# A change to a kernel

A Trainium2 kernel in Tile. Each change is traced through the code before it is run; then its result is given, and at the end why.

## The inputs

From the reference program:

~~~python
D_MODEL = 1024
BATCH = 1
SEQ = 1024
DEPTH = 2
DEC_BATCH = 8
DEC_SEQ = 16
PAST_LEN = 512
CHUNK = 64
Q_BLOCK = 128
N_MEM = 256
MLA_HEADS = 4
MLA_NOPE = 128
MLA_ROPE = 64
MLA_V = 128
MLA_Q_RANK = 384
MLA_KV_RANK = 256
MLA_WIDTH = MLA_HEADS * MLA_V
FOX_HEADS = 4
FOX_DIM = 64
FOX_WIDTH = FOX_HEADS * FOX_DIM
MEM_HEADS = 4
MEM_DIM = 64
MEM_WIDTH = MEM_HEADS * MEM_DIM
D_MIX = MLA_WIDTH + FOX_WIDTH + MEM_WIDTH
ROPE_THETA = 10000.0
NORM_EPS = 1e-6
NEG_INF = -1e30
MLA_SCALE = (MLA_NOPE + MLA_ROPE) ** -0.5
FOX_SCALE = FOX_DIM ** -0.5
MEM_SCALE = MEM_DIM ** -0.5
DEEPNORM_ALPHA = (2 * DEPTH) ** 0.25
DEEPNORM_BETA = (8 * DEPTH) ** -0.25
IN_SPLITS = (MLA_Q_RANK, MLA_KV_RANK, MLA_ROPE, MLA_WIDTH,
             FOX_WIDTH, FOX_WIDTH, FOX_WIDTH, FOX_HEADS, FOX_WIDTH,
             MEM_WIDTH, MEM_WIDTH)
D_IN = sum(IN_SPLITS)
kernel_name = 'hybrid_mla_fox_mem_streaming_step'
_drawn_inputs = setup_inputs
def setup_inputs(seed: int = 0) -> dict:
    key = jax.random.key(seed)
    ks = jax.random.split(key, 24)
    f32 = jnp.float32
    nrm = lambda k, shape: jax.random.normal(k, shape, dtype=f32)
    return {
        'x_prompt': nrm(ks[0], (BATCH, SEQ, D_MODEL)),
        'x_sample': nrm(ks[1], (DEC_BATCH, DEC_SEQ, D_MODEL)),
        'cache_mla_latent': nrm(ks[2], (DEPTH, DEC_BATCH, PAST_LEN, MLA_KV_RANK)),
        'cache_mla_krope': nrm(ks[3], (DEPTH, DEC_BATCH, PAST_LEN, MLA_ROPE)),
        'cache_fox_k': nrm(ks[4], (DEPTH, DEC_BATCH, PAST_LEN, FOX_HEADS, FOX_DIM)),
        'cache_fox_v': nrm(ks[5], (DEPTH, DEC_BATCH, PAST_LEN, FOX_HEADS, FOX_DIM)),
        'cache_fox_logf': jax.nn.log_sigmoid(3.0 + nrm(ks[6], (DEPTH, DEC_BATCH, PAST_LEN, FOX_HEADS))),
        'cache_mem_k': nrm(ks[7], (DEPTH, DEC_BATCH, N_MEM, MEM_HEADS, MEM_DIM)),
        'cache_mem_v': nrm(ks[8], (DEPTH, DEC_BATCH, N_MEM, MEM_HEADS, MEM_DIM)),
        'mem_prompt': nrm(ks[9], (BATCH, N_MEM, D_MODEL)),
        'w_in': nrm(ks[10], (DEPTH, D_MODEL, D_IN)) * D_MODEL ** -0.5,
        'b_fox_f': 3.0 + 0.5 * nrm(ks[11], (DEPTH, FOX_HEADS)),
        'mla_q_norm': 1.0 + 0.01 * nrm(ks[12], (DEPTH, MLA_Q_RANK)),
        'mla_kv_norm': 1.0 + 0.01 * nrm(ks[13], (DEPTH, MLA_KV_RANK)),
        'w_uq': nrm(ks[14], (DEPTH, MLA_Q_RANK, MLA_HEADS * (MLA_NOPE + MLA_ROPE))) * MLA_Q_RANK ** -0.5,
        'w_ukv': nrm(ks[15], (DEPTH, MLA_KV_RANK, MLA_HEADS * (MLA_NOPE + MLA_V))) * MLA_KV_RANK ** -0.5,
        'w_mem_kv': nrm(ks[16], (DEPTH, D_MODEL, 2 * MEM_WIDTH)) * D_MODEL ** -0.5,
        'w_out': nrm(ks[17], (DEPTH, D_MIX, D_MODEL)) * (D_MIX ** -0.5 * DEEPNORM_BETA),
        'ln_g': 1.0 + 0.01 * nrm(ks[18], (DEPTH, D_MODEL)),
        'ln_b': 0.01 * nrm(ks[19], (DEPTH, D_MODEL)),
    }
def setup_inputs(seed=0):
    import zlib
    import numpy as np
    out = dict(_drawn_inputs(seed))
    spreads = {}
    factors = {'cache_mla_latent': 3.771,
     'cache_mla_krope': 7.307,
     'cache_fox_k': 2.768,
     'cache_fox_logf': 8.0,
     'cache_mem_k': 4.762,
     'cache_mem_v': 3.72,
     'mla_q_norm': 8.0,
     'mla_kv_norm': 5.693,
     'w_uq': 2.893,
     'ln_g': 4.092,
     'ln_b': 4.099}
    for name, (base, spread) in spreads.items():
        noise = np.random.default_rng([zlib.crc32(name.encode()), seed]).standard_normal(out[name].shape)
        drawn = base * np.exp(spread * noise) if base else spread * noise
        out[name] = __import__('jax').numpy.asarray(drawn.astype(out[name].dtype))
    for name, factor in factors.items():
        out[name] = (out[name] * factor).astype(out[name].dtype)
    return out
~~~

## The kernel

This version passes the check below. Parts that the changes do not touch are left out, as marked.

~~~python
from contextlib import ExitStack
import numpy as np
import concourse.bass as bass
import concourse.tile as tile
from concourse import mybir
from concourse._compat import with_exitstack
F32 = mybir.dt.float32
F32R = mybir.dt.float32r
AF = mybir.ActivationFunctionType
ALU = mybir.AluOpType
AX = mybir.AxisListType.X
P = 128
D = 1024
L = 2
NT = 8
NB = 8
TS = 16
PAST = 512
NMEM = 256
RQ = 384
RKV = 256
EPS = 1e-6
MLA_SCALE = float((128 + 64) ** -0.5)
S64 = 0.125
ALPHA = float((2 * L) ** 0.25)
BIG = 1e30
C_Q, C_KV, C_KR, C_GM = 0, 384, 640, 704
C_FQ, C_FK, C_FV, C_FL, C_GF = 1216, 1472, 1728, 1984, 1988
C_MQ, C_GE = 2244, 2500
EARLY, LRW = 612, 306
U_SLOTS = 25
W_SLOTS = 9
EM = (4,6,8)
PD = 1
X_SLOTS = 10
P_SLOTS = 5
T_SLOTS = 2
ETAIL = 2
NXD = 2
PER = 4
PERF = 1
BGF = True
PERL = 2
PERQ = 2
PERT = 8
GE0 = 4
ZPER = 1
ST_BUFS = 4
XST_BUFS = 4
G_BUFS = 2
TH_BUFS = 3
SPR_BUFS = 3
QV_BUFS = 2
LAGM = 1
LAGF = 1
LAGA = 1
KVF = True
MEMBG = False
PERM = 1
QLN = 1
QLR = 4
PERR = 0
GTF = 0
WM0 = 2
WG1 = 1
WMQ = 2
QPO = True
RPOOL = (1, 3, 5, 7)
PRE = 9
JF = (2,3,1,0)
JA = (0,2,1,3)
TURN = (3,7)
class Enc:
    def __init__(self, tc, ctx, ins, outs):
# ... lines 75 to 78 left out
        pool = lambda name, bufs, **kw: ctx.enter_context(tc.tile_pool(name=name, bufs=bufs, **kw))
        self.cst = pool("cst", 1)
        self.up = pool("up", U_SLOTS)
        self.wp = pool("wp", W_SLOTS)
        self.xp = pool("xp", X_SLOTS)
        self.sp = pool("sp", 2)
        self.dr = pool("dr", 1, space=bass.MemoryType.DRAM)
        self.ps_s = pool("ps_s", 3, space=bass.MemoryType.PSUM)
        self.ps_x = pool("ps_x", 2, space=bass.MemoryType.PSUM)
        self.ps_t = pool("ps_t", 2, space=bass.MemoryType.PSUM)
# ... lines 89 to 94 left out
    def nm(self, s):
        self.n += 1
        return f"{s}_{self.n}"
    def u(self, shape, dt=F32, name="u"):
        return self.up.tile(shape, dt, tag="u", name=self.nm(name))
    def w(self, shape, dt=F32, name="w"):
        return self.wp.tile(shape, dt, tag="w", name=self.nm(name))
    def x(self, shape, dt=F32, name="x"):
        return self.xp.tile(shape, dt, tag="x", name=self.nm(name))
    def pw(self, shape, dt=F32, name="pw"):
        return self.sp.tile(shape, dt, tag="pw", bufs=P_SLOTS, name=self.nm(name))
    def ptw(self):
        return self.sp.tile([P, 2, 512], F32R, tag="ptw", bufs=T_SLOTS, name=self.nm("ptw"))
    def st(self, shape, dt=F32, name="st"):
        return self.sp.tile(shape, dt, tag="st", bufs=ST_BUFS, name=self.nm(name))
    def xst(self, shape, dt=F32, name="xst"):
        return self.sp.tile(shape, dt, tag="xst", bufs=XST_BUFS, name=self.nm(name))
    def g(self, shape, dt=F32, name="g"):
        return self.sp.tile(shape, dt, tag="g", bufs=G_BUFS, name=self.nm(name))
    def th(self, shape, dt=F32, name="th"):
        return self.sp.tile(shape, dt, tag="th", bufs=TH_BUFS, name=self.nm(name))
    def col(self, w=1, name="col"):
        return self.sp.tile([P, w], F32, tag=f"col{w}", bufs=4, name=self.nm(name))
    def xcol(self, w=1, name="xcol"):
        return self.sp.tile([P, w], F32, tag=f"xcol{w}", bufs=4, name=self.nm(name))
    def pss(self):
        return self.ps_s.tile([P, 512], F32, tag="s", name=self.nm("pss"))
    def pst(self):
        return self.ps_t.tile([P, 512], F32, tag="t", name=self.nm("pst"))
    def pso(self):
        return self.ps_o.tile([P, 256], F32, tag="o", name=self.nm("pso"))
    def psx(self):
        return self.ps_x.tile([P, 512], F32, tag="x", name=self.nm("psx"))
    def psj(self):
        return self.psw()[:, 0:256]
    def psw(self):
        return self.pss() if self.bg else self.psx()
    def load(self, dst, src):
        self.nc.sync.dma_start(dst, src)
    def store(self, dst, src):
        self.nc.sync.dma_start(dst, src)
    def f(self, ap):
        return ap.bitcast(F32)
    def split(self, hi, lo, ps, scale=None):
        nc = self.nc
        if scale is None:
            nc.scalar.copy(hi, ps)
            nc.vector.tensor_tensor(lo, ps, self.f(hi), op=ALU.subtract)
        else:
            nc.scalar.activation(hi, ps, AF.Copy if isinstance(scale, float) else AF.Identity, scale=scale)
            nc.vector.scalar_tensor_tensor(lo, ps, scale, self.f(hi), op0=ALU.mult, op1=ALU.subtract)
    def wsplit(self, hi, lo, raw):
        self.nc.scalar.copy(hi, raw)
        self.wn += 1
        dve = self.wdve if self.wdve < 2 else self.wn % 2
        (self.nc.vector if dve else self.nc.gpsimd).tensor_tensor(lo, raw, self.f(hi), op=ALU.subtract)
    def mm3(self, ps, pairs, first=True, last=True):
        n = len(pairs)
        for x, ((ah, al), (bh, bl)) in enumerate(pairs):
            self.nc.tensor.matmul(ps, ah, bh, start=first and x == 0, stop=False)
            self.nc.tensor.matmul(ps, ah, bl, start=False, stop=False)
            self.nc.tensor.matmul(ps, al, bh, start=False, stop=last and x == n - 1)
    def mm(self, ps, lhsT, rhs, start=True, stop=True):
        self.nc.tensor.matmul(ps, lhsT, rhs, start=start, stop=stop)
    def tr(self, out, in_):
        k = in_.shape[0]
        self.nc.tensor.transpose(out, in_, self.ident[:k, :k])
    def consts(self):
        nc, i = self.nc, self.i
        c = lambda shape, name: self.cst.tile(shape, F32, name=name)
        self.ident = c([P, P], "ident")
        self.load(self.ident, i["k_ident"])
        self.tri = c([P, P], "tri")
        self.ones = c([P, P], "ones")
        nc.gpsimd.memset(self.ones, 1.0)
        self.mhalf = c([P, 1], "mhalf")
        nc.gpsimd.memset(self.mhalf, -0.5)
        self.cos = c([P, 9, 32], "cos")
        self.sin = c([P, 9, 32], "sin")
    def late_consts(self):
        self.load(self.tri, self.i["k_tri"])
        self.load(self.cos, self.i["k_cos"])
        self.load(self.sin, self.i["k_sin"])
    def xpair(self, tiles, banks=None):
        out = []
        for kh in range(2):
            hi = self.u([P, 4, 256], F32R, "xh")
            lo = self.u([P, 4, 256], F32R, "xl")
            for kk in range(2):
                ps = (banks or [self.pst])[kk % len(banks or "1")]()
                v = ps.rearrange("p (k t) -> p k t", k=2)
                for a in range(2):
                    for b in range(2):
                        k = kh * 4 + kk * 2 + a
                        self.tr(v[:, a, b * P:(b + 1) * P], tiles[b][:, k * P:(k + 1) * P])
                self.split(hi[:, kk * 2:kk * 2 + 2, :], lo[:, kk * 2:kk * 2 + 2, :], v)
            out.append((hi, lo))
        return out
    def xsample(self, t):
        hi = self.u([P, 8, P], F32R, "xsh")
        lo = self.u([P, 8, P], F32R, "xsl")
        for kk in range(2):
            ps = self.pst()
            v = ps.rearrange("p (k t) -> p k t", k=4)
            for a in range(4):
                k = kk * 4 + a
                self.tr(v[:, a, :], t[:, k * P:(k + 1) * P])
            self.split(hi[:, kk * 4:kk * 4 + 4, :], lo[:, kk * 4:kk * 4 + 4, :], v)
        return hi, lo
    def xtok(self, X, i, k):
        if i == 8:
            return tuple(t[:, k, :] for t in X[4])
        return tuple(t[:, k % 4, (i % 2) * P:(i % 2 + 1) * P] for t in X[i // 2][k // 4])
    def wprep(self, src, parts):
        out = []
        n = sum(p[1] for p in parts)
        kn = 4 if n > P else 8
        for k0 in range(0, 8, kn):
            shape = [P, kn, n if n <= P or n > 256 else 256]
            raw = self.w(shape, name="raw")
            d0 = 0
            for c0, wd in parts:
                self.load(raw[:, :, d0:d0 + wd],
                          src[k0 * P:(k0 + kn) * P, c0:c0 + wd].rearrange("(k p) n -> p k n", p=P))
                d0 += wd
            hi = self.w(shape, F32R, "wh")
            lo = self.w(shape, F32R, "wl")
            self.wsplit(hi[:, :, :n], lo[:, :, :n], raw[:, :, :n])
            out += [(hi[:, k], lo[:, k]) for k in range(kn)]
        return out
    def tokproj(self, ps, X, i, W, n):
        self.mm3(ps[:, :n], [(self.xtok(X, i, k), tuple(t[:, :n] for t in W[k])) for k in range(8)])
    def featproj(self, ps, X, j, W, f):
        self.mm3(ps, [(tuple(t[:, f * P:(f + 1) * P] for t in W[k]),
                       tuple(t[:, k % 4, :] for t in X[j][k // 4])) for k in range(8)])
    def mem_prep(self, l):
        nc = self.nc
        M = []
        tiles = []
# ... lines 234 to 237 left out
        M = []
        for k in range(4):
            hi, lo = self.x([P, 2, 256], F32R, "mxh"), self.x([P, 2, 256], F32R, "mxl")
            v = (self.pss if k % 2 else self.pst)().rearrange("p (k t) -> p k t", k=2)
            for a in range(2):
                for b in range(2):
                    self.tr(v[:, a, b * P:(b + 1) * P], tiles[b][:, (2 * k + a) * P:(2 * k + a + 1) * P])
            self.split(hi, lo, v)
            M.append((hi, lo))
        yield
        def proj(ps, t, W):
            self.mm3(ps, [(tuple(m[:, k % 2, t * P:(t + 1) * P] for m in M[k // 2]), W[k])
                          for k in range(8)])
        KH = [self.x([P, 2, 256], F32R, "mkh") for _ in range(2)]
        KL = self.x([P, 2, 256], F32R, "mkl")
        V = [self.x([P, 4, P], F32R, "mv") for _ in range(2)]
        W = self.wprep(self.i["w_mem_kv"][l], [(0, 256)])
        for t in range(2):
            ps = self.psj()
            proj(ps, t, W)
            s = self.sp.tile([P, 4, 2, 64], F32, tag="spr", bufs=SPR_BUFS, name=self.nm("kd"))
            nc.scalar.copy(s, ps.rearrange("p (h d) -> p h d", h=4).unsqueeze(2).broadcast_to([P, 4, 2, 64]))
            self.store(self.o["p_mem_k"][l, 0, t * P:(t + 1) * P], s[:, :, 0, :])
            pt = self.pst()
            v = pt.rearrange("p (h t) -> p h t", h=4)
            for h in range(4):
                self.tr(v[:, h, :], s[:, h].rearrange("p a d -> p (a d)"))
            kc = slice(t * P, (t + 1) * P)
            for e in range(2):
                r = slice(e * 64, e * 64 + 64)
                nc.scalar.copy(KH[e][:, :, kc], v[:, e::2, :])
                nc.vector.tensor_tensor(KL[r, :, kc], v[r, e::2, :], self.f(KH[e][r, :, kc]), op=ALU.subtract)
        yield
        W = self.wprep(self.i["w_mem_kv"][l], [(256, 256)])
        for t in range(2):
            ps = self.psj()
            proj(ps, t, W)
            s = self.st([P, 256])
            nc.scalar.copy(s, ps)
            self.store(self.o["p_mem_v"][l, 0, t * P:(t + 1) * P], s.rearrange("p (h d) -> p h d", h=4))
            v = s.rearrange("p (h d) -> p h d", h=4)
            nc.vector.tensor_copy(V[t][:, :, 0:64], v)
            nc.gpsimd.tensor_tensor(V[t][:, :, 64:128], v, self.f(V[t][:, :, 0:64]), op=ALU.subtract)
        self.mkv = KH, KL, V
        yield
    def qproj(self, X, W, f, q, scale):
        nc = self.nc
        for j in range(4):
            ps = self.psj()
            self.featproj(ps, X, j, W, f)
            c = slice(j * 256, (j + 1) * 256)
            for e in range(2):
                a, b = slice(e * 64, e * 64 + 64), slice(64 - e * 64, 128 - e * 64)
                nc.scalar.activation(q[e][a, c], ps[a, :], AF.Copy, scale=scale)
                nc.vector.scalar_tensor_tensor(q[e][b, c], ps[a, :], scale, self.f(q[e][a, c]), op0=ALU.mult, op1=ALU.subtract)
    def gates(self, l, X, c0, chunks, more=None):
        nc = self.nc
        W = self.wprep(self.i["w_in"][l], [(c0, 256)])
        for j in range(4):
# ... lines 297 to 306 left out
            for f in range(2):
# ... lines 308 to 321 left out
                yield
    def gate(self, c, j, r=slice(0, P)):
        g = self.g([P, 256])
        self.load(g[r], self.gd[c][r, j * 256:(j + 1) * 256])
        return g
    def norm(self, p, sm, col):
        rs = col()
        self.nc.vector.reciprocal(rs, sm)
        self.nc.gpsimd.tensor_scalar(p, p, rs, 1.0, op0=ALU.mult, op1=ALU.mult)
    def xsoft(self, pss, p, n):
        self.soft(pss, p, n, self.xcol, [(0, 512), (512, 640)] if n == 640 else None)
    def cuts(self, n):
        m = n if n <= 512 else (512 if n != 640 else 320)
        return [(0, m)] + ([(m, n)] if m < n else [])
    def soft(self, pss, p, n, col=None, cut=None):
# ... lines 337 to 341 left out
        for x, (a, b) in enumerate(cut):
            nc.vector.tensor_reduce(nmx[:, x:x + 1], pss[x][:, :b - a], axis=AX, op=ALU.max, negate=True)
        if two:
            nc.vector.tensor_tensor(nmx[:, 0:1], nmx[:, 0:1], nmx[:, 1:2], op=ALU.min)
# ... lines 346 to 350 left out
    def soft_bias(self, pss, p, n, col=None):
        nc = self.nc
        col = col or self.col
        nmx, sm = col(2), col()
        cut = [(0, min(n, 512))] + ([(512, n)] if len(pss) == 2 else [])
        for x, (a, b) in enumerate(cut):
            nc.vector.tensor_tensor_reduce(out=p[:, a:b], in0=pss[x][:, :b - a], in1=p[:, a:b], op0=ALU.add, op1=ALU.min, scale=1.0,
                                           scalar=nmx[:, 0:1] if x else 3.0e38, accum_out=nmx[:, x:x + 1])
        nc.scalar.activation(p[:, :n], p[:, :n], AF.Exp, bias=nmx[:, len(cut) - 1:len(cut)], scale=-1.0, accum_out=sm)
        self.norm(p[:, :n], sm, col)
    def pv(self, Ps, nks, mmf):
# ... lines 362 to 364 left out
        for g in range(0, nkb, 2):
# ... lines 366 to 368 left out
            for kb in order[g:g + 2]:
# ... lines 370 to 373 left out
                if both > 1:
                    pieces.append((kb, slice(c, c + w), slice(qs[0] * P, 256), kb == 0, kb == order[-1]))
                else:
                    pieces += [(kb, slice(c + (x - qs[0]) * P, c + (x - qs[0] + 1) * P), slice(x * P, (x + 1) * P),
                                kb == 0, kb == nks[x] - 1) for x in qs]
                c += w
            pt = self.ptw()
            self.split(pt[:, 0, :c], pt[:, 1, :c], ps[:, :c])
            for kb, cs, qc, first, last in pieces:
                mmf(pt, cs, kb, qc, first, last)
    def pv64(self, po, v, pt, cs, qc, first, last, thin):
        h, l = pt[:, 0, cs], pt[:, 1, cs]
        if thin:
            self.mm(po[0:64, qc], v[:, 0:64], h, first, False)
            self.mm(po[0:64, qc], v[:, 64:128], h, False, False)
            self.mm(po[0:64, qc], v[:, 0:64], l, False, last)
        elif first:
            self.mm(po[:, qc], v, h, True, False)
            self.mm(po[0:64, qc], v[:, 0:64], l, False, False)
        else:
            self.mm(po[0:64, qc], v[:, 0:64], l, False, False)
            self.mm(po[:, qc], v, h, False, last)
    def o64(self, ps, c, e, j, thin=False):
        nc = self.nc
        r = slice(e * 64, e * 64 + 64)
        g = self.gate(c, j, r)
        t = self.th([P, 256])
        if thin:
            nc.vector.tensor_tensor(t[r], ps[0:64, :], g[r], op=ALU.mult)
        else:
            nc.scalar.copy(t[64:128, :], ps[64:128, :])
            nc.vector.tensor_tensor(t[0:64, :], ps[0:64, :], t[64:128, :], op=ALU.add)
            nc.vector.tensor_tensor(t[r], t[0:64, :], g[r], op=ALU.mult)
        self.store(self.md[j][r, c, :], t[r])
    def mem_attn(self, q, KV, h):
        nc = self.nc
        KH, KL, V = KV
        e = h % 2
        r = slice(e * 64, e * 64 + 64)
        for j in range(4):
            ps = self.pss()
            pr = self.pw([P, 2, 256], name="pm")
            nmx, sm = self.col(2), self.col(2)
            for x in range(2):
                tk = slice((2 * j + x) * P, (2 * j + x + 1) * P)
                s = ps[:, x * 256:(x + 1) * 256]
                self.mm(s, q[:, tk], KH[e][:, h // 2, :], True, False)
                self.mm(s, q[r, tk], KL[r, h // 2, :], False, True)
            nc.vector.tensor_reduce(nmx, ps.rearrange("p (x k) -> p x k", x=2), axis=AX, op=ALU.max, negate=True)
            for x in range(2):
                nc.scalar.activation(pr[:, x, :], ps[:, x * 256:(x + 1) * 256], AF.Exp, bias=nmx[:, x:x + 1], accum_out=sm[:, x:x + 1])
            rs = self.col(2)
            nc.vector.reciprocal(rs, sm)
            for x in range(2):
                nc.gpsimd.tensor_scalar(pr[:, x, :], pr[:, x, :], rs[:, x:x + 1], 1.0, op0=ALU.mult, op1=ALU.mult)
            def later(j=j, pr=pr):
                po = self.pso()
                def f(pt, cs, kb, qc, first, last):
                    self.pv64(po, V[kb][:, h, :], pt, cs, qc, first, last, False)
                self.pv([pr[:, 0, :], pr[:, 1, :]], (2, 2), f)
                self.o64(po, 6 + h // 2, e, j)
            yield later
    def fox_kv(self, l, X, p):
        nc = self.nc
        more = [(EARLY + 46, 46)] if p else [(C_FL, 4), (EARLY, 46)]
        W = self.wprep(self.i["w_in"][l], [(C_FK + p * P, P), (C_FV + p * P, P)] + more)
        wide = 302 if p else 306
        if p == 0:
            self.early = self.u([P, 9, 96], name="early")
        KH = [self.u([P, 2, 512], F32R, "fkh") for _ in range(2)]
        KL = [self.x([P, 512], F32R, "fkl") for _ in range(2)]
        V = [self.x([P, 2, 2, P], F32R, "fv") for _ in range(4)]
        pt = None
        for i in range(9):
            ps = self.psw()
            self.tokproj(ps, X, i, W, wide)
            nc.scalar.copy(self.early[:, i, p * 50:p * 50 + wide - 256], ps[:, 256:wide])
            kd = self.sp.tile([P, 2, 2, 64], F32, tag="spr", bufs=SPR_BUFS, name=self.nm("kd"))
            pk = ps[:, 0:P].rearrange("p (h d) -> p h d", h=2)
            pv = ps[:, P:256].rearrange("p (h d) -> p h d", h=2)
# ... lines 454 to 469 left out
            v = V[i // 2][:, i % 2]
            nc.vector.tensor_copy(v[:, :, 0:64], s)
            nc.gpsimd.tensor_tensor(v[:, :, 64:128], s, self.f(v[:, :, 0:64]), op=ALU.subtract)
            if i % 2 == 0:
                pt = self.pst()
            pv2 = pt.rearrange("p (h t) -> p h t", h=2)
            for e in range(2):
                self.tr(pv2[:, e, (i % 2) * P:(i % 2 + 1) * P], kd[:, e].rearrange("p a d -> p (a d)"))
            if i % 2 == 1:
                kh = KH[i // 4]
                kc = slice((i // 2 % 2) * 256, (i // 2 % 2) * 256 + 256)
                nc.scalar.copy(kh[:, :, kc], pv2)
                for e in range(2):
                    r = slice(e * 64, e * 64 + 64)
                    nc.vector.tensor_tensor(KL[i // 4][r, kc], pv2[r, e, :], self.f(kh[r, e, kc]), op=ALU.subtract)
            yield
        self.fkv = KH, KL, V
    def fox_attn(self, q, KV, h, ckb, ncq):
        nc = self.nc
        KH, KL, V = KV
        e = h % 2
        r = slice(e * 64, e * 64 + 64)
        for j in JF:
            pr = []
            for x in range(2):
                i = 2 * j + x
                n = (i + 1) * P
                tk = slice(i * P, (i + 1) * P)
                p = self.pw([P, D], name="pf")
                nc.gpsimd.tensor_scalar(p[:, :n], ckb[:, :n], 1.0, ncq[:, h, i:i + 1], op0=ALU.mult, op1=ALU.add)
                nc.gpsimd.affine_select(p[:, n - P:n], p[:, n - P:n], pattern=[[-1, P]], compare_op=ALU.is_ge,
                                        fill=BIG, base=0, channel_multiplier=1)
                pss = []
                for a in range(0, n, 512):
                    b = min(n, a + 512)
                    ps = self.pss()
                    self.mm(ps[:, :b - a], q[:, tk], KH[a // 512][:, e, 0:b - a], True, False)
                    self.mm(ps[:, :b - a], q[r, tk], KL[a // 512][r, 0:b - a], False, True)
                    pss.append(ps)
                self.soft_bias(pss, p, n)
                pr.append(p)
            def later(j=j, pr=pr):
                po = self.pso()
                def f(pt, cs, kb, qc, first, last):
                    self.pv64(po, V[kb // 2][:, kb % 2, e, :], pt, cs, qc, first, last, j == 0)
                self.pv(pr, (2 * j + 1, 2 * j + 2), f)
                self.o64(po, 4 + h // 2, e, j, j == 0)
            yield later
    def forget(self, l):
        nc = self.nc
        bf = self.sp.tile([P, 4], F32, tag="bf", bufs=1, name=self.nm("bf"))
# ... lines 521 to 533 left out
        nc.vector.scalar_tensor_tensor(t, t, 2.0, uu, op0=ALU.add, op1=ALU.mult)
        nc.vector.scalar_tensor_tensor(x, x, 0.0, t, op0=ALU.min, op1=ALU.subtract)
        self.store(self.o["p_logf"][l, 0].rearrange("(i p) h -> p i h", p=P), x[:, 0:8, :])
        self.store(self.o["s_logf"][l].rearrange("b t h -> (b t) h"), x[:, 8, :])
# ... lines 538 to 542 left out
        ps = self.psj()
        v = ps[:, 0:32].rearrange("p (i h) -> p i h", i=8)
        self.mm(v, self.tri, x[:, 0:8, :], True, False)
        self.mm(v, self.ones, ex, False, True)
        cum = self.sp.tile([P, 4, 8], F32, tag="cum", bufs=1, name=self.nm("cum"))
        ncq = self.sp.tile([P, 4, 8], F32, tag="ncq", bufs=1, name=self.nm("ncq"))
# ... lines 549 to 557 left out
    def ckb(self, h):
        t = self.u([P, D], name="ckb")
        self.load(t, self.ckd[h:h + 1, :].partition_broadcast(P))
        return t
    def rope(self, dst, src, i, nh, eng):
        c = self.cos[:, i, :].unsqueeze(1).broadcast_to([P, nh, 32])
        s = self.sin[:, i, :].unsqueeze(1).broadcast_to([P, nh, 32])
        t = [self.sp.tile([P, 4, 32], F32, tag="th", bufs=TH_BUFS, name=self.nm("rt"))[:, :nh, :] for _ in range(2)]
        x1, x2 = src[:, :, 0:32], src[:, :, 32:64]
        eng.tensor_tensor(t[0], x2, s, op=ALU.mult)
        eng.tensor_tensor(t[1], x2, c, op=ALU.mult)
        eng.tensor_tensor(dst[:, :, 0:32], x1, c, op=ALU.mult)
        eng.tensor_tensor(dst[:, :, 32:64], x1, s, op=ALU.mult)
        eng.tensor_tensor(dst[:, :, 0:32], dst[:, :, 0:32], t[0], op=ALU.subtract)
        eng.tensor_tensor(dst[:, :, 32:64], dst[:, :, 32:64], t[1], op=ALU.add)
    def rstd(self, ss, n):
        self.nc.gpsimd.tensor_scalar(ss, ss, 1.0 / n, EPS, op0=ALU.mult, op1=ALU.add)
        self.nc.gpsimd.tensor_tensor(ss, ss, self.mhalf, op=ALU.pow)
    def lowrank(self, l, X):
        nc = self.nc
        o = self.o
        H = [self.u([P, 2, 512], name="h") for _ in range(5)]
# ... lines 580 to 583 left out
        HY = self.u([P, 8, P], name="hy")
# ... lines 585 to 588 left out
        W = self.wprep(self.i["w_in"][l], [(0, LRW)])
# ... lines 590 to 594 left out
        W = self.wprep(self.i["w_in"][l], [(LRW, LRW)])
        qg = self.sp.tile([P, 3], F32, tag="qg", bufs=1, name=self.nm("qg"))
# ... lines 597 to 623 left out
        def turn(src, tl):
            pt = self.pst()
            for a, i in enumerate(tl):
                self.tr(pt[:, a * P:(a + 1) * P], src(i))
            return pt
        cq = lambda c: lambda i: H[i // 2][:, i % 2, c * P:(c + 1) * P]
        krs = lambda i: kr[:, i].rearrange("p a d -> p (a d)")
        CQ, LT = [], []
        for n, i in enumerate(order):
# ... lines 633 to 649 left out
            if g == 0:
                CQ += [(self.u([P, D], F32R, "cqh"), self.u([P, D], F32R, "cql")) for _ in range(3)]
                LT += [(self.u([P, D], F32R, "lth"), self.u([P, D], F32R, "ltl")) for _ in range(2)]
                KRH = self.u([P, D], F32R, "krh")
                KRL = self.u([P, D], F32R, "krl")
            if g == 1:
                self.wq0 = self.wmla("w_uq", l, 0, 3)
            tl = range(g * 4, g * 4 + 4)
            cs = slice(g * 512, g * 512 + 512)
            for c in range(3):
                self.split(CQ[c][0][:, cs], CQ[c][1][:, cs], turn(cq(c), tl), scale=qg[:, c:c + 1])
            for c in range(2):
                lt = (lambda i: H[i // 2][:, i % 2, RQ:512]) if c == 0 else lambda i: HY[:, i, :]
                self.split(LT[c][0][:, cs], LT[c][1][:, cs], turn(lt, tl))
            self.split(KRH[:, cs], KRL[:, cs], turn(krs, tl))
            for a in range(2):
                self.store(o["p_lat"][l, 0, g * 512 + a * 256:g * 512 + a * 256 + 256, 0:P].rearrange("(a p) r -> p a r", p=P),
# ... lines 667 to 671 left out
    def wrope(self, l, t):
        wq = self.i["w_uq"][l].rearrange("(k p) (h c) -> p k h c", p=P, h=4)
        tv = t.rearrange("p k (h c) -> p k h c", h=4)
        for k in range(3):
            self.load(tv[:, k], wq[:, k, :, 128:192])
    def qrope(self, l, CQ):
# ... lines 678 to 683 left out
        QR = [self.u([P, D], F32R, "qr") for _ in range(4)]
        pt = None
        for i in range(8):
# ... lines 687 to 694 left out
            if i % 2 == 1:
                c = slice((i // 2) * 256, (i // 2 + 1) * 256)
                for h in range(4):
                    e, g = h % 2, h // 2
                    a, b = slice(e * 64, e * 64 + 64), slice(64 - e * 64, 128 - e * 64)
                    self.split(QR[h][a, c], QR[h][b, c], v[a, g, :], scale=MLA_SCALE)
                yield
        self.qr = QR
    def qturn(self, ps, i, alloc):
        s = alloc([P, 4, 64], name="qs")
        self.nc.scalar.copy(s, ps.rearrange("p (h c) -> p h c", h=4))
        q = alloc([P, 4, 64], name="qrt")
        self.rope(q, s, i, 4, self.nc.gpsimd if i in RPOOL else self.nc.vector)
        return q
    def s_qrope(self, l, dst):
        w = self.w([P, 3, 256], name="wr")
        self.wrope(l, w)
        ps = self.psj()
# ... lines 713 to 718 left out
        Q = self.pw([64, 4, 2, 64], name="qrs")
# ... lines 720 to 723 left out
    def qput(self, q, h, src, scale=1.0):
        self.nc.scalar.activation(q[:, :, :, h * TS:(h + 1) * TS], src.rearrange("p (a b t) -> p a b t", b=2, t=TS), AF.Copy, scale=scale)
    def qlat(self, l, dst):
        nc = self.nc
        QL = self.pw([P, 2, 4, 2, 64], name="ql")
# ... lines 729 to 752 left out
    def mla_v(self, l, LT, p):
# ... lines 754 to 760 left out
        V = [(self.u([P, 4, 2, P], F32R, "vh"), self.u([P, 4, 2, P], F32R, "vl")) for _ in range(2)]
        for i in range(8):
            ps = self.psj()
            self.mm3(ps, [(tuple(t[:, i * P:(i + 1) * P] for t in LT[c]), (wt[:, 0, c, :], wt[:, 1, c, :])) for c in range(2)])
            self.split(V[i // 4][0][:, i % 4], V[i // 4][1][:, i % 4], ps.rearrange("p (h d) -> p h d", h=2))
        return V
    def wmla(self, src, l, h, k):
        w = self.i[src][l].rearrange("(k p) (h c) -> p k h c", p=P, h=4)
        raw = self.w([P, k, P], name="raw")
        self.load(raw, w[:, :, h, 0:P])
        wt = self.w([P, 2, k, P], F32R, "wqk")
        self.wsplit(wt[:, 0], wt[:, 1], raw)
        return wt
    def mla_x(self, src, l, X, h, alloc, scale=None, wt=None):
        k = len(X)
        wt = self.wmla(src, l, h, k) if wt is None else wt
        T = (alloc([P, D], F32R, "xnh"), alloc([P, D], F32R, "xnl"))
        for c in (slice(0, 512), slice(512, D)):
            ps = self.psw()
            self.mm3(ps, [((wt[:, 0, x, :], wt[:, 1, x, :]), tuple(t[:, c] for t in X[x])) for x in range(k)])
            self.split(T[0][:, c], T[1][:, c], ps, scale=scale)
        return T
    def mla_attn(self, Q, K, QR, KR, V, h):
        nc = self.nc
        e = h % 2
        r = slice(e * 64, e * 64 + 64)
        for j in JA:
            pr = []
            for x in range(2):
                i = 2 * j + x
                n = (i + 1) * P
                tk = slice(i * P, (i + 1) * P)
                pss = []
                for a, b in self.cuts(n):
                    ps = self.pss()
                    s = ps[:, :b - a]
                    self.mm(s, Q[0][:, tk], K[0][:, a:b], True, False)
                    self.mm(s, Q[0][:, tk], K[1][:, a:b], False, False)
                    self.mm(s, Q[1][:, tk], K[0][:, a:b], False, False)
                    self.mm(s, QR[:, tk], KR[0][:, a:b], False, False)
                    self.mm(s, QR[r, tk], KR[1][r, a:b], False, True)
                    if b == n:
                        nc.vector.memset(ps[0:64, n - a - 64:n - a], -BIG)
                    pss.append(ps)
                p = self.pw([P, D], name="pa")
                self.soft(pss, p, n)
                pr.append(p)
            def later(j=j, pr=pr):
                po = self.pso()
                def f(pt, cs, kb, qc, first, last):
                    vh, vl = (t[:, kb % 4, e, :] for t in V[kb // 4])
                    self.mm(po[:, qc], vh, pt[:, 0, cs], first, False)
                    self.mm(po[:, qc], vh, pt[:, 1, cs], False, False)
                    self.mm(po[:, qc], vl, pt[:, 0, cs], False, last)
                self.pv(pr, (2 * j + 1, 2 * j + 2), f)
                g = self.gate(h, j)
                nc.vector.tensor_tensor(g, po, g, op=ALU.mult)
                self.store(self.md[j][:, h, :], g)
            yield later
    def spr(self, dt=F32):
        return self.sp.tile([P, 640], dt, tag="spr", bufs=SPR_BUFS, name=self.nm("spr"))
    def mask(self, kind, p):
        t = self.xst([P, P], name="msk")
        self.load(t, self.i["k_msk"][:, kind, p, :])
        return t
    def s_keys(self, src, x):
        raw = self.x([P, 2, 256], name="kraw")
        self.load(raw, src.rearrange("(a p) d -> p a d", p=P))
        pt = self.psx()
        v = pt.rearrange("p (c t) -> p c t", c=2)
        for c in range(2):
            for a in range(2):
                self.tr(v[:, c, a * P:(a + 1) * P], raw[:, a, c * P:(c + 1) * P])
        kt = self.x([P, 2, 256], name="kT")
        (self.nc.scalar.copy if x else self.nc.vector.tensor_copy)(kt, v)
        return kt
    def s_vals(self, src):
        raw = self.x([P, 2, 256], name="vraw")
        self.load(raw, src.rearrange("(a p) d -> p a d", p=P))
        return raw
    def s_q(self, kind, n, p):
        t = self.sp.tile([P, 3, P], F32, tag="qv", bufs=QV_BUFS, name=self.nm("qv"))
        self.load(t[:, :2], self.qd[kind][:, :2, p])
        if n == 3:
            self.load(t[0:64, 2], self.qd[kind][0:64, 2, p])
            self.load(t[64:128, 2, 64:128], self.qd[kind][0:64, 2, p, 64:128])
        return t
    def s_row(self, b, c):
        return slice(b * 64 + c * 32, b * 64 + c * 32 + 32)
    def s_scores_heads(self, ps, q, K):
        for a in range(len(K[0])):
            for b in range(2):
                for c in range(2):
                    r = self.s_row(b, c)
                    self.mm(ps[r, a * 256:(a + 1) * 256], q[:, c, r], K[b][a][:, c, :])
    def s_scores_heads_new(self, o, q, new):
        for b in range(2):
            for c in range(2):
                r = self.s_row(b, c)
                self.mm(o[r, :], q[:, c, r], new[:, c * P:(c + 1) * P])
    def s_scores(self, ps, q, K, kr):
        for a in range(len(K[0])):
            cols = slice(a * 256, (a + 1) * 256)
            for c in range(3):
                for b in range(2):
                    r = slice(b * 64, b * 64 + 64)
                    if c < 2:
                        self.mm(ps[r, cols], q[:, c, r], K[b][a][:, c, :], c == 0, False)
                    else:
                        self.mm(ps[r, cols], q[r, 2, r], kr[r, cols], False, True)
    def s_scores_new(self, o, q, new, kr):
        for c in range(2):
            self.mm(o, q[:, c, :], new[:, c * P:(c + 1) * P], c == 0, False)
        self.mm(o, q[0:64, 2, :], kr, False, True)
    def s_pv(self, p, nk, src, new, heads):
        nkb = 2 * nk + (new is not None)
# ... lines 877 to 883 left out
        V = [[self.s_vals(src(b, a)) for a in range(nk)] for b in range(2)]
        yield
        po = self.psx()[:, 0:P if heads else 256]
        for kb in range(nkb):
            first, last = kb == 0, kb == nkb - 1
            for b in range(2):
# ... lines 890 to 894 left out
                else:
                    r = slice(b * 64, b * 64 + 64)
                    self.mm(po[r, :], ph[:, kb * P + b * 64:kb * P + b * 64 + 64], v, first, last)
        yield
# ... lines 899 to 905 left out
    def s_query(self, s, c, dst, scale):
        pt = self.pst()
        self.tr(pt[:, 0:P], s)
        bd = self.x([P, 4, 2, 64], name="bd")
        self.nc.gpsimd.memset(bd, 0.0)
        for e in range(2):
            r = slice(e * 64, e * 64 + 64)
            self.qput(bd[r], 2 * c + e, pt[r, 0:P], scale)
        self.store(dst[:, c], bd.rearrange("p a b r -> p a (b r)"))
    def s_diag(self, pt, ot, p):
        for c in range(2):
            for e in range(2):
                r = slice(e * 64, e * 64 + 64)
                src = pt[r, 0:P].rearrange("p (b h t) -> p b h t", b=2, h=4)[:, :, 2 * c + e, :]
                dst = ot[r, c, p * 32:(p + 1) * 32].rearrange("p (b t) -> p b t", b=2)
                (self.nc.vector.tensor_copy if e else self.nc.scalar.copy)(dst, src)
    def s_mem(self, l):
        kv = lambda n, b, a: self.i[n][l, b].rearrange("t h d -> t (h d)")
        self.sx = self.sp.tile([P, 3, 256], F32, tag="sx", bufs=1, name=self.nm("sx"))
        ot = self.sx[:, 0, :].rearrange("p (c t) -> p c t", c=2)
        for p in range(4):
            K = []
# ... lines 928 to 931 left out
            def scores(p=p, K=K, q=q):
                pr = self.spr()
                ps = self.psx()
                self.s_scores_heads(ps, q, K)
                self.xsoft([ps], pr, 256)
                yield
                for pt in self.s_pv(pr, 1, lambda b, a: kv("cache_mem_v", 2 * p + b, a), None, True):
                    yield
                self.s_diag(pt, ot, p)
            yield scores
    def s_cum(self, l):
# ... lines 943 to 952 left out
        ps = self.pss()
        pn = self.pss()
        v = lambda t: t.rearrange("p b h -> p (b h)")
        for k in range(4):
            o = ps[0:32, k * P:(k + 1) * P]
            self.mm(o, v(lc[:, k]), self.tri, True, k == 0)
            if k:
                self.mm(o, v(ex[:, k - 1]), self.ones, False, True)
        o = pn[0:32, 0:TS]
        self.mm(o, v(ln), self.tri[0:TS, 0:TS], True, False)
        self.mm(o, v(ex[:, 3]), self.ones[:, 0:TS], False, True)
        s = self.spr()
# ... lines 965 to 967 left out
    def s_foxnew(self, s, p):
        pt = self.pst()
        self.tr(pt[:, 0:P], s)
        new = self.st([P, P], name="fnew")
        self.nc.scalar.copy(new, pt[:, 0:P])
        self.store(self.fnd[:, p * P:(p + 1) * P], new)
    def s_fox(self, l):
        nc = self.nc
        cq = self.sp.tile([P, 4], F32, tag="scq", bufs=1, name=self.nm("scq"))
# ... lines 977 to 983 left out
        for p in range(4):
            K = []
# ... lines 986 to 1012 left out
    def s_mla(self, l):
        nc = self.nc
        A = self.sx
        OL = self.u([P, 2, 4, P], name="ol")
        lat = lambda b, a: self.i["cache_mla_latent"][l, b, a * 256:(a + 1) * 256]
        for p in range(4):
            K = []
# ... lines 1020 to 1025 left out
            KR = self.x([P, 512], name="krs")
# ... lines 1027 to 1032 left out
            q = self.s_q(2, 3, p)
            def scores(p=p, K=K, KR=KR, q=q):
                pr = self.spr()
                pss = [self.psx(), self.psx()]
# ... lines 1037 to 1049 left out
    def s_mla_out(self, l):
        nc = self.nc
        OL = self.ol
# ... lines 1053 to 1065 left out
        def units():
            yield from self.s_mem(l)
            yield "flush"
            while self.stage < 1:
                yield
            self.nc.gpsimd.tensor_copy(self.otf[:, 2:4], self.sx[:, 0, :].rearrange("p (c t) -> p c t", c=2))
            yield from self.s_fox(l)
            while self.stage < 2:
                yield
            yield from self.s_mla(l)
# ... lines 1076 to 1090 left out
    def wout(self, l):
        WO = []
        for e in range(8):
            raw = self.w([P, D], name="raw")
            self.load(raw, self.i["w_out"][l, e * P:(e + 1) * P, :])
            hi = self.u([P, D], F32R, "woh")
            lo = self.u([P, D], F32R, "wol")
            self.wsplit(hi, lo, raw)
            WO.append((hi, lo))
        return WO
# ... lines 1101 to 1152 left out
    def layer(self, l, X, xin, after, early, more=None):
        nc = self.nc
        w_in = self.i["w_in"][l]
        d = lambda shape, name, dt=F32: self.dr.tile(shape, dt, name=self.nm(name))
# ... lines 1157 to 1166 left out
        def drain(g):
            for _ in g:
                pass
        def attn(units, lag, *fills):
            last = []
            for later in units:
                for fill, per in fills:
                    for _ in range(per):
                        next(fill, None)
                if len(last) == lag:
                    last.pop(0)()
                last.append(later)
            for later in last:
                later()
# ... lines 1181 to 1189 left out
        W = self.wprep(w_in, [(C_MQ, 256)])
        QM = [self.u([P, D], F32R, "qm") for _ in range(4)]
        for f in range(2):
            self.qproj(X, W, f, QM[2 * f:2 * f + 2], S64)
        ps = self.psj()
# ... lines 1195 to 1199 left out
        def memu():
            for h in range(4):
                yield from self.mem_attn(QM[h], self.mkv, h)
# ... lines 1203 to 1205 left out
        def kvf():
            if KVF:
                yield from kv
            yield from gf
# ... lines 1210 to 1218 left out
        for p in range(2):
# ... lines 1220 to 1225 left out
            KV = self.fkv
            W = self.wprep(w_in, [(C_FQ + p * P, P)])
            QF = [self.u([P, D], F32R, "qf") for _ in range(2)]
# ... lines 1229 to 1234 left out
            def foxu():
                for e in range(2):
                    h = 2 * p + e
                    yield from self.fox_attn(QF[e], KV, h, self.ckb(h), ncq)
# ... lines 1239 to 1242 left out
        def step(n):
            for _ in range(n):
                next(sg, None)
        for x, _ in enumerate(self.lowrank(l, X)):
            if x > 0:
                step(PERL)
        CQ, LT, KR = self.lr
        ql = self.qlat(l, self.qd[2][:, 0:2])
        Q = []
# ... lines 1252 to 1258 left out
        for _ in self.qrope(l, CQ):
# ... lines 1260 to 1263 left out
        QR = self.qr
        self.stage = 2
        step(PERQ)
        V = [self.mla_v(l, LT, 0), None]
        step(PERQ)
        K = [self.mla_x("w_ukv", l, LT, 0, self.w), None, None, None]
# ... lines 1270 to 1284 left out
        def fill(all=False):
            for _ in range(1000 if all else PERT):
                next(sg, None)
# ... lines 1288 to 1290 left out
    def main(self):
        i, o = self.i, self.o
        xs = i["x_sample"].rearrange("b t d -> (b t) d")
        yd = [self.dr.tile([P, D], F32, name=self.nm("yd")) for _ in range(9)]
        x0 = lambda t: xs if t == 8 else i["x_prompt"][0, t * P:(t + 1) * P, :]
        X = []
        def xload(j):
            tl = []
            for b in range(2):
                t = self.pw([P, D], name="x")
                self.load(t, x0(2 * j + b))
                tl.append(t)
            X.append(self.xpair(tl, [self.pst, self.pss]))
        def more():
            for j in range(1, 4):
                xload(j)
                if j == 2:
                    self.late_consts()
                yield
            t = self.pw([P, D], name="x")
            self.load(t, x0(8))
            X.append(self.xsample(t))
            yield
# ... lines 1314 to 1334 left out
        def after1(t, y):
            if t < 8:
                self.store(o["yp"][0, t * P:(t + 1) * P, :], y)
                return
            for c in (slice(0, 512), slice(512, D)):
                self.store(o["ys"].rearrange("b t d -> (b t) d")[:, c], y[:, c])
        self.layer(0, X, x0, after0, self.mem_prep(1), more())
        self.layer(1, nx, lambda t: yd[t], after1, iter(()))
_INS = ['x_prompt', 'x_sample', 'cache_mla_latent', 'cache_mla_krope', 'cache_fox_k', 'cache_fox_v', 'cache_fox_logf',
        'cache_mem_k', 'cache_mem_v', 'mem_prompt', 'w_in', 'b_fox_f', 'mla_q_norm', 'mla_kv_norm', 'w_uq', 'w_ukv',
        'w_mem_kv', 'w_out', 'ln_g', 'ln_b']
_OUTS = [("yp", (1, 1024, 1024)), ("ys", (8, 16, 1024)),
# ... lines 1347 to 1375 left out
def tile_kernel(ctx, tc, ins, outs):
    Enc(tc, ctx, ins, outs).main()
def kernel(**inputs):
# ... lines 1379 to 1385 left out
    for n, a in given.items():
        arrays[f"in_{n}_dram"] = a
        ins[n] = nc.dram_tensor(f"in_{n}_dram", a.shape, mybir.dt.from_np(a.dtype), kind="ExternalInput").ap()
    for x, (n, shape) in enumerate(_OUTS):
        outs[n] = nc.dram_tensor(f"out_{x}_dram", shape, F32, kind="ExternalOutput").ap()
# ... lines 1391 to 1395 left out
~~~

## The check

Each version is built for the chip and then run in the instruction-level simulator with its race detector on. The run must end, and the outputs must be finite and agree with the reference within bounds. A version can fail by a data race, a semaphore race, a deadlock, NaN or inf, wrong values, a read of memory that it has not written, or a refusal by the build. The simulator fills memory that was never written with NaN and refuses most reads of bytes that still belong to an earlier tile. Tile gives a tile its slot at its first write; tiles of one tag take their slots in the order in which the code first writes them, while other ready work may be reordered; a deadlock over slots is found when the kernel is built.

## Change 1, to the kernel above

~~~diff
--- before.py
+++ after.py
@@ -249,7 +249,7 @@
             self.mm3(ps, [(tuple(m[:, k % 2, t * P:(t + 1) * P] for m in M[k // 2]), W[k])
                           for k in range(8)])
         KH = [self.x([P, 2, 256], F32R, "mkh") for _ in range(2)]
-        KL = self.x([P, 2, 256], F32R, "mkl")
+        KL = [self.x([P, 2, 256], F32R, "mkl") for _ in range(2)]
         V = [self.x([P, 4, P], F32R, "mv") for _ in range(2)]
         W = self.wprep(self.i["w_mem_kv"][l], [(0, 256)])
         for t in range(2):
@@ -264,9 +264,7 @@
                 self.tr(v[:, h, :], s[:, h].rearrange("p a d -> p (a d)"))
             kc = slice(t * P, (t + 1) * P)
             for e in range(2):
-                r = slice(e * 64, e * 64 + 64)
-                nc.scalar.copy(KH[e][:, :, kc], v[:, e::2, :])
-                nc.vector.tensor_tensor(KL[r, :, kc], v[r, e::2, :], self.f(KH[e][r, :, kc]), op=ALU.subtract)
+                self.split(KH[e][:, :, kc], KL[e][:, :, kc], v[:, e::2, :])
         yield
         W = self.wprep(self.i["w_mem_kv"][l], [(256, 256)])
         for t in range(2):
@@ -409,7 +407,6 @@
         nc = self.nc
         KH, KL, V = KV
         e = h % 2
-        r = slice(e * 64, e * 64 + 64)
         for j in range(4):
             ps = self.pss()
             pr = self.pw([P, 2, 256], name="pm")
@@ -418,7 +415,7 @@
                 tk = slice((2 * j + x) * P, (2 * j + x + 1) * P)
                 s = ps[:, x * 256:(x + 1) * 256]
                 self.mm(s, q[:, tk], KH[e][:, h // 2, :], True, False)
-                self.mm(s, q[r, tk], KL[r, h // 2, :], False, True)
+                self.mm(s, q[:, tk], KL[e][:, h // 2, :], False, True)
             nc.vector.tensor_reduce(nmx, ps.rearrange("p (x k) -> p x k", x=2), axis=AX, op=ALU.max, negate=True)
             for x in range(2):
                 nc.scalar.activation(pr[:, x, :], ps[:, x * 256:(x + 1) * 256], AF.Exp, bias=nmx[:, x:x + 1], accum_out=sm[:, x:x + 1])
@@ -441,7 +438,7 @@
         if p == 0:
             self.early = self.u([P, 9, 96], name="early")
         KH = [self.u([P, 2, 512], F32R, "fkh") for _ in range(2)]
-        KL = [self.x([P, 512], F32R, "fkl") for _ in range(2)]
+        KL = [[self.x([P, 512], F32R, "fkl") for _ in range(2)] for _ in range(2)]
         V = [self.x([P, 2, 2, P], F32R, "fv") for _ in range(4)]
         pt = None
         for i in range(9):
@@ -476,19 +473,16 @@
             for e in range(2):
                 self.tr(pv2[:, e, (i % 2) * P:(i % 2 + 1) * P], kd[:, e].rearrange("p a d -> p (a d)"))
             if i % 2 == 1:
-                kh = KH[i // 4]
                 kc = slice((i // 2 % 2) * 256, (i // 2 % 2) * 256 + 256)
-                nc.scalar.copy(kh[:, :, kc], pv2)
+                nc.scalar.copy(KH[i // 4][:, :, kc], pv2)
                 for e in range(2):
-                    r = slice(e * 64, e * 64 + 64)
-                    nc.vector.tensor_tensor(KL[i // 4][r, kc], pv2[r, e, :], self.f(kh[r, e, kc]), op=ALU.subtract)
+                    nc.vector.tensor_tensor(KL[i // 4][e][:, kc], pv2[:, e, :], self.f(KH[i // 4][:, e, kc]), op=ALU.subtract)
             yield
         self.fkv = KH, KL, V
     def fox_attn(self, q, KV, h, ckb, ncq):
         nc = self.nc
         KH, KL, V = KV
         e = h % 2
-        r = slice(e * 64, e * 64 + 64)
         for j in JF:
             pr = []
             for x in range(2):
@@ -504,7 +498,7 @@
                     b = min(n, a + 512)
                     ps = self.pss()
                     self.mm(ps[:, :b - a], q[:, tk], KH[a // 512][:, e, 0:b - a], True, False)
-                    self.mm(ps[:, :b - a], q[r, tk], KL[a // 512][r, 0:b - a], False, True)
+                    self.mm(ps[:, :b - a], q[:, tk], KL[a // 512][e][:, 0:b - a], False, True)
                     pss.append(ps)
                 self.soft_bias(pss, p, n)
                 pr.append(p)
@@ -783,7 +777,6 @@
     def mla_attn(self, Q, K, QR, KR, V, h):
         nc = self.nc
         e = h % 2
-        r = slice(e * 64, e * 64 + 64)
         for j in JA:
             pr = []
             for x in range(2):
@@ -798,7 +791,7 @@
                     self.mm(s, Q[0][:, tk], K[1][:, a:b], False, False)
                     self.mm(s, Q[1][:, tk], K[0][:, a:b], False, False)
                     self.mm(s, QR[:, tk], KR[0][:, a:b], False, False)
-                    self.mm(s, QR[r, tk], KR[1][r, a:b], False, True)
+                    self.mm(s, QR[:, tk], KR[1][:, a:b], False, True)
                     if b == n:
                         nc.vector.memset(ps[0:64, n - a - 64:n - a], -BIG)
                     pss.append(ps)
~~~

### Trace

1. The hunks, in order.
   - `mem_prep`: `KL` goes from one x-tag tile `[P,2,256]` to two.
   - `mem_prep` write: `self.split(KH[e][:, :, kc], KL[e][:, :, kc], v[:, e::2, :])` replaces a full-height copy and a half-height subtract.
   - `mem_attn`: `r` is dropped, and the second matmul contracts 128 rows of `q` with `KL[e]`.
   - `fox_kv`: `KL` goes from two x tiles `[P,512]` to four, indexed `[i // 4][e]`.
   - `fox_kv` write: the residual covers all partitions.
   - `fox_attn`: full-height second matmul with `KL[a // 512][e]`.
   - `mla_attn`: full-height `QR` and `KR[1]`; no tile is added.

2. Are the `mem_prep` operands legal and written? `v` is `[128,4,128]`, so `v[:, e::2, :]` is `[128,2,128]` and matches both destinations. `split` copies on ScalarE, then VectorE subtracts with one PSUM input (`ps`) and one SBUF input (`hi`). The PSUM page of the Trainium skill allows VectorE at most one PSUM tensor input, and this instruction has one. Trips t=0 and t=1 fill `kc` 0:128 and 128:256, so each `KL[e]` is wholly written. Closed.

3. Does the full-height product stay right in `mem_attn`? `qproj` puts the high part of head e in rows `a` and the low part in rows `b` of `q[e]`. The key was doubled by `broadcast_to([P, 4, 2, 64])`, so both halves of `v` hold the same 64 features. The second matmul now gives (q_hi + q_lo)·K_lo. It adds the tiny q_lo·K_lo term, which belongs to the exact product. Closed for values.

4. The same for fox and mla. `kd[:, e]` is a `[P,2,64]` block flattened to 128 features, and `pv2[:, e, :]` has 128 rows; lines 454 to 469, which fill `kd`, are left out, but the retained `q[:, tk]` by `KH` matmul contracts both halves. Full-height `KL` has the same source rows. For mla, `self.split(KRH[:, cs], KRL[:, cs], turn(krs, tl))` writes all 128 rows of `KRL` for both column halves g=0 and g=1, while `QR[h]` gets high and low rows in `qrope`. Reads are defined and finite. Closed.

5. Slots: does the x tag still suffice inside `mem_prep`? `X_SLOTS = 10`, and each tile is 2048 bytes per partition, so pool bytes do not grow. `M` takes 8 slots. First writes then run `KH[0]` (9), `KL[0]` (10), `KH[1]` (11), `KL[1]` (12), `V[0]` (13), `V[1]` (14). Before, the order was `KH[0]`, `KL`, `KH[1]`, `V`, `V`: 13 in all. In both, the eleventh must await an `M` tile, whose last reads are the V projection. Those matmuls need W and `psj`, not the blocked tiles. Both K-projection transposes fit the two `ps_t` slots, and the V projection takes no `pst`. PE can therefore go on, `M` is released, and the writes follow. Closed, as far as lines 234 to 237 allow.

6. How many x tiles last through memory attention? `self.mkv = KH, KL, V` holds 2+2+2 = 6, formerly 5. Every tile is read by later heads: `KH[e]`/`KL[e]` for heads 2 and 3, and `V[kb][:, h, :]` up to head 3. None is free until near the end of the 16 units.

7. What is first-written while these live? `kvf` does `if KVF: yield from kv`, with `KVF = True`, and `attn` calls `next(fill, None)` between units, with `ZPER = 1`. The call itself is in left-out layer lines; the names indicate `kv` is fox_kv for p=0 as the fill of `memu`. One trip i then goes with each memory unit, so trips 0 to 8 are issued among units 0 to 8 of 16.

8. Old fox first writes: i=0 `V[0]`, i=1 `KL[0]`, i=2 `V[1]`, i=4 `V[2]`, i=5 `KL[1]`, i=6 `V[3]`. With 5 memory tiles, the first five fox tiles fill slots 6 to 10. Only `V[3]` at i=6 waits for memory attention. At i=7 the residual write goes to `KL[1]`, already placed, so the transposed PSUM tile of trips 6 and 7 is released. The wait holds only `s` tiles. This resolves why 11 tiles over 10 slots worked.

9. New fox first writes: i=0 `V[0]` (7), i=1 `KL[0][0]` (8) and `KL[0][1]` (9), i=2 `V[1]` (10), with 6 memory tiles below. At i=4 `V[2]` is the eleventh and has no slot. At i=5 `KL[1][0]` and `KL[1][1]` are twelfth and thirteenth, and tag order puts them behind `V[2]`. All wait for memory tiles to be released.

10. What do these blocked writes hold? At i=4 `pt = self.pst()` takes a `ps_t` slot; its transposes need only `kd`. It is freed only after both residual subtracts of i=5, which have no slot. At i=6 another `pst` takes the second slot; its residuals at i=7 also go to `KL[1]`. So both `ps_t` banks (bufs 2) are held from trip 6 until memory attention is over.

11. Does memory attention need `ps_t` afterwards? Units 7 to 15 still run `later`, which calls `self.pv([pr[:, 0, :], pr[:, 1, :]], (2, 2), f)`. `pv` fills a `ps` and splits it into `ptw`; the allocation is among left-out lines 366 to 368. `pst` is used for transposes in `turn`, `xsample` and `mem_prep`, though the exact line is unseen. If it is `pst`, `pv` of unit 7 waits for a `ps_t` slot, that slot waits for `KL[1]`, `KL[1]` waits for a memory x tile, and that tile waits for units 7 to 15. The cycle is closed. Reordering cannot let a later x tile pass the blocked `V[2]`, since first writes of one tag keep code order.

12. Could a memory tile be released early? `KH[0]` and `KL[0]` end after head 2, units 8 to 11; `later` of units 7 to 10 sits before that. Each `pr` holds one of `P_SLOTS = 5` until its `later` is done, so score work also stalls a few units on. With unit 6 the last unit whose `later` could precede the block, tiles up to unit 11 need about five `pr` tiles, near the limit; and `V[2]` would take the first released slot only, with `KL[1][0]` and `KL[1][1]` needing two more while `KH[1]`, `KL[1]` and both `V` last to head 3. Two tiles come free against three needed. The cycle stands.

13. Later phases: fox p=0 holds 4 KL and 4 V, 8 of 10, formerly 6. If kv for p=1 is prefetched, or sample code takes `kraw`, `kT` and `vraw` there, pressure rises too; those calls are left out.

14. Weighing. Arithmetic, operand legality and initialised reads all hold. The fault met first is slot exhaustion in the x tag: 6 + 8 = 14 tiles over 10 slots, where the residual writes that free `ps_t` come after the tenth. The forecast is a deadlock over slots found by the build, resting on the unseen `pst` in `pv` and the unseen `attn` call.

Verdict before the run: it deadlocks (chance of passing: 9 in 100).

### Result

The version deadlocked.

~~~text
DeadlockException: Deadlock detected!
Tile qg_2906_14792 (needed by I-14793, InstDMACopy from kernel.py::133) is waiting for a slot of tag 'qg' of pool 'sp' (bufs=1); all of that tag's slots are held by qg_1026_5379.
Tile qv_821_4383 (needed by I-4384, InstDMACopy from kernel.py::133) is waiting for a slot of tag 'qv' of pool 'sp' (bufs=2); all of that tag's slots are held by qv_515_2786, qv_594_3125.
Tile pst_280_1568 (needed by I-1569, InstMatmult from kernel.py::161) is waiting for a slot of tag 't' of pool 'ps_t' (bufs=2); all of that tag's slots are held by pst_251_1418, pst_278_1564.
Tile g_310_1726 (needed by I-1727, InstDMACopy from kernel.py::133) is waiting for a slot of tag 'g' of pool 'sp' (bufs=2); all of that tag's slots are held by g_282_1580, g_295_1654.
Tile pss_370_2005 (needed by I-2009, InstMatmult from kernel.py::158) is waiting for a slot of tag 's' of pool 'ps_s' (bufs=3); all of that tag's slots are held by pss_331_1810, pss_344_1875, pss_357_1940.
Tile pm_332_1811 (needed by I-1819, InstActivation from kernel.py::421) is waiting for a slot of tag 'pw' of pool 'sp' (bufs=5); all of that tag's slots are held by pm_258_1442, pm_271_1516, pm_285_1588, pm_298_1662, pm_313_1734.
Tile fkl_194_1107 (needed by I-1494, InstTensorTensor from kernel.py::479) is waiting for a slot of tag 'x' of pool 'xp' (bufs=10); all of that tag's slots are held by fkl_191_1104, fkl_192_1105, fkl_193_1106, fv_195_1108, fv_196_1109, fv_197_1110, mkh_94_407, mkl_96_409, mv_97_410, mv_98_411.
Tile wh_466_2562 (needed by I-2564, InstTensorCopy from kernel.py::147) is waiting for a slot of tag 'w' of pool 'wp' (bufs=9); all of that tag's slots are held by raw_465_2560, wh_318_1750, wh_321_1756, wh_437_2358, wh_463_2556, wl_319_1751, wl_322_1757, wl_438_2359, wl_464_2557.
Tile psx_349_1890 (needed by I-1891, InstMatmult from kernel.py::154) is waiting for a slot of tag 'x' of pool 'ps_x' (bufs=2); all of that tag's slots are held by psx_323_1760, psx_336_1825.
[cut]
~~~

## Trying a fix

Steps 9 to 12 found it. fkl_194 is the last `KL` tile of `fox_kv`, the thirteenth x tile; fv_197 and fkl_193 took the two released. The repair tried next restores slots taken by doubled residuals, within SBUF; it must also release memory tiles before `pw` fills.

~~~diff
--- before.py
+++ after.py
@@ -33,7 +33,7 @@
 EM = (4,6,8)
 PD = 1
-X_SLOTS = 10
+X_SLOTS = 12
 P_SLOTS = 5
-T_SLOTS = 2
+T_SLOTS = 1
 ETAIL = 2
 NXD = 2
@@ -1192,5 +1192,5 @@
             self.s_query(s[:, c * P:(c + 1) * P], c, self.qd[0], S64)
         def memu():
-            for h in range(4):
+            for h in (0, 2, 1, 3):
                 yield from self.mem_attn(QM[h], self.mkv, h)
         self.wdve = 0
~~~

One `ptw` slot of 4096 bytes pays for two x slots of 2048. With 12, only the last `KL` tile and `V[3]` wait, and the head order releases `KH[0]` and `KL[0]` after eight units. Fox keeps 8 tiles and leaves 4 free, as before. In `pv` each `ptw` tile is consumed before the next is needed. The risks are an unseen holder of two `ptw` tiles, and prefetch of the second fox pair. Chance of passing: 77 in 100.

The patched version passed the check.

The run confirms that the build and every check pass with both hunks together; the patched version was not run on a chip. It cures the slot cycle and keeps all full-height products, but gives up the second `ptw` buffer. "must ... release memory tiles before `pw` fills" is false: the message shows `pw` full and two memory tiles released all the same, since the score matmuls that release them need `pss`, not `pw`. The new head order was not tested by a run alone; under the old order `KH[0]` and `KL[0]` had come free too, so the head order is likely not needed. One more x slot would already place `fkl_194`.

## Why change 1 failed

A tag's tiles take slots in the code order of their first writes, by the stated check, so a cycle arises when the blocked write is also what frees a PSUM bank without which the releasing phase cannot go on to release the slot. Here `fkl_194` has no slot, so `pst_251` and, by the names, `pst_278` stay held and `pst_280` waits. The five `pm` tiles then stay held, the three `pss` tiles with them, and `pss_370` waits, so head 3's score matmuls, which would release a third memory tile, cannot finish. Before the change, 5 memory and 5 fox tiles filled the ten slots and both fox residual tiles were among them; only `V[3]` waited, and it holds no transpose bank.

On a chip. The build stops while the instructions are being ordered, so no program exists and nothing reaches a chip.

The trace in hindsight. Steps 9 to 12 decided it; "Two tiles come free against three needed" matches the ten holders.

Step 12 is wrong on detail. "`later` of units 7 to 10 sits before that": `later` reads no `KH` or `KL`; the release needs only score matmuls, and those need `pss`. "tiles up to unit 11 need about five `pr` tiles": `pm_332` has no slot, yet `pss_331`, `pss_344` and `pss_357` were written.

Step 11's "`pv` of unit 7 waits": by the names the first blocked is `pst_280`, likely for unit 5. Step 12's "With unit 6 the last unit whose `later` could precede the block" is then off too: likely unit 4. Step 10's "both residual subtracts of i=5, which have no slot": `fkl_193` got one; only `fkl_194` did not.

Steps 7 and 11 rested on the left-out fill call and the `pv` pool; the message supports both. The later pressure of step 13 does not stop the patched version.

To carry over. When a change adds tiles to a tag shared by two interleaved phases, count first writes in code order against the slots plus the tiles that can still be released while the write waits. Check whether the blocked write is the reader that must free a PSUM bank the releasing phase needs.
